# A change to a kernel

A Trainium2 kernel in raw Bass. Each change is traced through the code before it is run; then its result is given, and at the end why.

## The inputs

From the reference program:

~~~python
D_MODEL = 1024
BATCH = 1
SEQ = 1024
DEPTH = 2
N_A_LAYERS = (DEPTH + 1) // 2
N_B_LAYERS = DEPTH // 2
DEEPNORM_ALPHA = (2.0 * DEPTH) ** 0.25
DEEPNORM_BETA = (8.0 * DEPTH) ** -0.25
LN_EPS = 1e-5
RMS_EPS = 1e-5
GLA_HEADS = 4
GLA_DK_TOTAL = D_MODEL // 2
GLA_DV_TOTAL = D_MODEL
GLA_DK = GLA_DK_TOTAL // GLA_HEADS
GLA_DV = GLA_DV_TOTAL // GLA_HEADS
GLA_GATE_RANK = 16
GLA_GATE_TAU = 16.0
GLA_CHUNK = 64
GLA_IN = 2 * GLA_DK_TOTAL + 2 * GLA_DV_TOTAL + GLA_GATE_RANK
SWA_GROUPS = ((128, 1), (512, 4), (2048, 16))
SWA_N_GROUPS = len(SWA_GROUPS)
SWA_HEAD_DIM = 128
SWA_Q_HEADS = 8
SWA_KV_HEADS = 2
SWA_REP = SWA_Q_HEADS // SWA_KV_HEADS
SWA_OUT = SWA_Q_HEADS * SWA_HEAD_DIM
SWA_Q_TOTAL = SWA_N_GROUPS * SWA_OUT
SWA_IN = SWA_Q_TOTAL + SWA_OUT
SWA_KV_HALF = SWA_N_GROUPS * SWA_KV_HEADS * SWA_HEAD_DIM
SWA_KV_TOTAL = 2 * SWA_KV_HALF
SWA_BLOCK = 128
ROPE_THETA = 10000.0
N_MIXERS = 2
RMS_EPS_2 = 1e-6
Q_BLOCK = 128
MAX_POS_OFFSET = 4096
DA_HEADS = 8
def setup_inputs(seed=0):
    out = dict(first_inputs(seed))
    for name, value in second_inputs(seed + 1).items():
        if name != "x":
            out[name + "_2"] = value
    return out
def setup_inputs(seed=0):
    import zlib
    import numpy as np
    out = dict(_drawn_inputs(seed))
    spreads = {}
    factors = {'gla_w_a2': 2.706,
     'gla_b_a2': 6.492,
     'gla_norm_g': 8.0,
     'norm_g0_2': 6.451,
     'lam_q1_2': 7.681,
     'lam_k1_2': 5.957,
     'lam_q2_2': 5.891,
     'lam_k2_2': 8.0,
     'subln_g_2': 6.041,
     'ada_b1_2': 5.0,
     'norm_g1_2': 8.0,
     'q_a_norm_g_2': 8.0,
     'kv_a_norm_g_2': 8.0,
     'final_norm_g_2': 2.965}
    for name, (base, spread) in spreads.items():
        noise = np.random.default_rng([zlib.crc32(name.encode()), seed]).standard_normal(out[name].shape)
        drawn = base * np.exp(spread * noise) if base else spread * noise
        out[name] = __import__('jax').numpy.asarray(drawn.astype(out[name].dtype))
    for name, factor in factors.items():
        out[name] = (out[name] * factor).astype(out[name].dtype)
    return out
~~~

## The kernel

This version passes the check below. Parts that the changes do not touch are left out, as marked.

~~~python
import math
from collections import namedtuple
from contextlib import ExitStack
import numpy as np
import concourse.bass as bass
from concourse import mybir
F32 = mybir.dt.float32
F32R = mybir.dt.float32r
I32 = mybir.dt.int32
ALU = mybir.AluOpType
ACT = mybir.ActivationFunctionType
AX = mybir.AxisListType
P = 128
S = 1024
D = 1024
KT = D // P
NT = S // P
# ... lines 18 to 25 left out
SWA_HEADS, SWA_KV, SWA_GROUPS = 8, 2, ((128, 1), (512, 4), (2048, 16))
DA_HEADS, DA_QK = 8, 64
MLA_HEADS, MLA_Q_LORA, MLA_KV_LORA, MLA_NOPE, MLA_ROPE = 8, 384, 256, 128, 64
LAMBDA_INIT = 0.8 - 0.6 * math.exp(-0.3 * 0)
SLOTS = dict(gate=2, gla=6 * GLA_HEADS, out0=8, swa=SWA_KV * (6 + 16), out1=8, da=4 * DA_HEADS, out2=8,
             mla_in=6 + 8, mla=2 + 8, out3=8)
FIRST, _n = {}, 0
for _name, _count in SLOTS.items():
    FIRST[_name] = _n
    _n += _count
N_SLOTS = _n
# ... lines 37 to 46 left out
        self.x_t, self.w_slots, self.vecs_in, self.ident_in, self.c_in, self.ada_t = (
            d[n] for n in ("x_t", "w_slots", "vecs_in", "ident_in", "c_in", "ada_t"))
# ... lines 49 to 55 left out
def weight_stream(nc, g, block, name, per=2):
    lo, hi = FIRST[name] + 4, min(FIRST[name] + SLOTS[name] + 4, N_SLOTS)
    n_pairs = (hi - lo) // 2
    def loads(sp):
        if n_pairs <= 0:
            return
        with sp.Fori(0, n_pairs) as i:
            for u in range(2):
                sp.wait_ge(g.raw_free, i * 2 + (lo + u - 1))
                sp.dma_start(g.w_raw[:, u, :], g.w_slots[bass.ds(i * 2 + (lo + u), 1), :, :]
                             .rearrange("o p n -> (o p) n")).then_inc(g.raw_full[u], 16)
# ... lines 67 to 69 left out
def pool_product(nc, out, in0, in1, op):
    for c in column_parts(4):
        last = nc.gpsimd.tensor_tensor(out[:, c], in0[:, c], in1[:, c], op)
    return last
def pool_high(nc, out, raw):
    for c in column_parts(2):
        nc.gpsimd.tensor_scalar(out[:, c], raw[:, c], 1.0, 0.0, ALU.mult, ALU.add)
def split_slot(nc, pool, g, base, off):
    u = base % 2
    pool.wait_ge(g.raw_full[u], off * 8 + 16 * (base // 2 + 1))
    pool.wait_ge(g.slot_done, off + (base - 1))
    pool.sem_inc(g.split_begun, 1)
    pool_high(nc, g.w_hi[:, u, :], g.w_raw[:, u, :])
    pool.drain()
    pool_product(nc, g.w_lo[:, u, :], g.w_raw[:, u, :], g.w_hi[:, u, :], ALU.subtract)\
        .then_inc(g.w_ready, 1)
    pool.drain()
    pool.sem_inc(g.raw_free, 1)
def split_slots(nc, pool, g, name):
    lo, hi = FIRST[name] + 2, min(FIRST[name] + SLOTS[name] + 2, N_SLOTS)
# ... lines 90 to 93 left out
def project_half(nc, g, dst, u, half, x_hi, x_lo, k_tiles=range(KT), first_block=0, signal=None, weights=None):
    n = len(k_tiles)
    both_hi, both_lo = weights or (g.w_hi, g.w_lo)
    for j, k in enumerate(k_tiles):
        w_hi = both_hi[:, u, (first_block + j) * P:(first_block + j + 1) * P]
        w_lo = both_lo[:, u, (first_block + j) * P:(first_block + j + 1) * P]
# ... lines 100 to 113 left out
def gate_phase(nc, g):
    s0 = FIRST["gate"]
    with ExitStack() as ctx:
# ... lines 117 to 122 left out
        def _(sp):
            for i in range(4):
                sp.dma_start(g.o_t[:, 2 * i:2 * i + 2, :], g.x_t[2 * i:2 * i + 2].rearrange("k p s -> p k s"))\
                    .then_inc(x_in[i], 16)
                if i < 2:
                    sp.dma_start(g.w_raw[:, i, :], g.w_slots[i]).then_inc(g.raw_full[i], 16)
            sp.dma_start(g.vecs[:, :], g.vecs_in).then_inc(m.const_in, 16)
            sp.dma_start(g.ident[:, :], g.ident_in).then_inc(m.const_in, 16)
            for u in range(2):
                sp.wait_ge(g.raw_free, u + 1)
                sp.dma_start(g.w_raw[:, u, :], g.w_slots[2 + u]).then_inc(g.raw_full[u], 16)
            sp.wait_ge(g.raw_free, s0 + 3)
            sp.dma_start(g.w_raw[:, 0, :], g.w_slots[s0 + 4]).then_inc(g.raw_full[0], 16)
            sp.wait_ge(m.const_in, 32)
        @block.gpsimd
        def _(pool):
            nc.gpsimd.memset(g.ones[:, :], 1.0).then_inc(m.ones_ready, 1)
            for u in range(2):
                pool.wait_ge(g.raw_full[u], 16)
                pool.sem_inc(g.split_begun, 1)
                pool_high(nc, g.w_hi[:, u, :], g.w_raw[:, u, :])
                pool.drain()
                pool_product(nc, g.w_lo[:, u, :], g.w_raw[:, u, :], g.w_hi[:, u, :], ALU.subtract)\
                    .then_inc(g.w_ready, 1)
                pool.drain()
                pool.sem_inc(g.raw_free, 1)
            split_slot(nc, pool, g, s0 + 2, 0)
        @block.tensor
        def _(pe):
            pe.wait_ge(m.ones_ready, 1)
            keep_busy(nc, g, g.pj[:, 0, :], 40)
            pe.wait_ge(g.w_ready, s0 + 1)
# ... lines 155 to 163 left out
            pe.wait_ge(g.w_ready, s0 + 2)
# ... lines 165 to 179 left out
        def _(dve):
            for k in range(KT):
                dve.wait_ge(m.x_hi_ready, k + 1)
                nc.vector.tensor_tensor(g.x_lo[:, k, :], g.o_t[:, k, :], g.x_hi[:, k, :], ALU.subtract).then_inc(m.x_lo_ready, 1)
            dve.wait_ge(m.a_hi_ready, 1)
            nc.vector.tensor_tensor(a_lo[:, 0, :], g.pj[:, 0, :], a_hi[:, 0, :], ALU.subtract).then_inc(m.a_lo_ready, 1)
# ... lines 186 to 190 left out
def gla_phase(nc, g):
    s0 = FIRST["gla"]
    N_ROWS = 48
    with ExitStack() as ctx:
        sb = lambda n, shape, dt=F32: ctx.enter_context(nc.sbuf_tensor(n, shape, dt))
# ... lines 196 to 229 left out
        def _(sp):
# ... lines 231 to 234 left out
            sp.wait_ge(g.raw_free, s0 + 2)
            sp.dma_start(g.w_raw[:, 1, :], g.w_slots[s0 + 3]).then_inc(g.raw_full[1], 16)
            weight_stream(nc, g, block, "gla")(sp)
        @block.tensor
        def _(pe):
            def start_slot(h, j):
                pe.wait_ge(g.w_ready, h * 6 + (s0 + j + 1))
# ... lines 242 to 257 left out
            def out_products(k):
                if k == 0:
                    pe.wait_ge(g.w_ready, s0 + GLA_HEADS * 6 + 2)
# ... lines 261 to 372 left out
        def _(act):
            act.sem_inc(m.ms_read, 1)
# ... lines 375 to 465 left out
        def _(pool):
            split_slot(nc, pool, g, s0 + 1, 0)
            with pool.Fori(0, GLA_HEADS) as h:
# ... lines 469 to 489 left out
                pool_product(nc, qe[:, :], qe[:, :], q_t[:, :], ALU.mult).then_inc(m.qe_ready, 1)
# ... lines 491 to 495 left out
                pool_product(nc, kd_t[:, :], kd_t[:, :], k_t[:, :], ALU.mult).then_inc(m.kdt_ready, 1)
# ... lines 497 to 499 left out
        def _(dve):
# ... lines 501 to 516 left out
            dve.sem_inc(m.head_end, 1)
# ... lines 518 to 542 left out
            for h in range(GLA_HEADS):
# ... lines 544 to 549 left out
                def sub(n):
# ... lines 551 to 557 left out
                    nc.vector.tensor_tensor(d_[:, :, :w // 2], ref, view[:, :, :w // 2], ALU.subtract).then_inc(m.subs, 1)
# ... lines 559 to 586 left out
                nc.vector.tensor_tensor(kd_t[:, :].rearrange("p (n w) -> p n w", w=CHUNK),
                                        last[:, :, CHUNK - 1:CHUNK].broadcast_to([P, CHUNKS, CHUNK]), last,
                                        ALU.subtract).then_inc(m.kde_ready, 1)
# ... lines 590 to 611 left out
                if h == GLA_HEADS - 1:
                    for k in range(GLA_EARLY):
                        dve.wait_ge(m.o_hi_ready, k + 1)
                        nc.vector.scalar_tensor_tensor(out=g.x_lo[:, k, :], in0=g.o_t[:, k, :], scalar=0.5, in1=g.x_hi[:, k, :],
                                                       op0=ALU.mult, op1=ALU.subtract).then_inc(m.o_lo_ready, 1)
# ... lines 617 to 625 left out
                dve.sem_inc(m.head_end, 1)
# ... lines 627 to 637 left out
def last_weights(g, slot):
    free = [g.x_lo[:, r, :] for r in (4, 5, 6)] + [g.x_hi[:, r, :] for r in range(7)]
    return (g.w_hi[:, slot, :], g.w_lo[:, slot, :]) if slot < 2 else tuple(free[2 * (slot - 2):2 * (slot - 2) + 2])
EARLY = {3: (KT - 1, ((0, 0), (0, 1), (1, 0))), 0: (GLA_EARLY, ((0, 0), (0, 1), (1, 0), (1, 1))), 1: (KT - 1, ((0, 0), (0, 1))), 2: (KT - 1, ((0, 0), (0, 1)))}
def out_phase(nc, g, idx):
    s0 = FIRST[f"out{idx}"]
    center, rms, final = idx < 2, idx > 0, idx == 3
    both = center and rms
    first, begun = EARLY[idx]
    to_split = KT if final else first
    split_of = lambda half, k: half * (KT - first) + k - first + 1
    N_ROWS = 24
    with ExitStack() as ctx:
        sb = lambda n, shape, dt=F32: ctx.enter_context(nc.sbuf_tensor(f"out{idx}_" + n, shape, dt))
        n_own = 1 if final else KT - 2
        own_hi, own_lo = sb("w_hi", [P, n_own, S], F32R), sb("w_lo", [P, n_own, S], F32R)
        if idx == 0:
            g.swa_ahead = (own_hi[:, 3, :], own_hi[:, 4, :])
# ... lines 656 to 658 left out
        acc2 = sb("sum2", [P, 2, HALF]) if center else acc
        sq2 = sb("squares2", [P, 2, HALF]) if both else sq
        names = ("hi_ready split unit_done evac sums_ready sq_ready sq_used "
                 + "acc_ready sum_done var_ready rs_ready scaled " * center + "sq2_ready sq2_used acc3_ready " * both
                 + "ss2_done rs2_ready " * rms + "h_scaled " * (rms and not final) + "h_ready x_out " * final
                 + "x_ready x_out hi2_ready lo2_ready " * (not final) + "tables " * center).split()
        m = semaphores(nc, f"out{idx}_", names)
        res_in = [nc.alloc_semaphore(f"out{idx}_res{i}") for i in range(8)]
        block = ctx.enter_context(nc.Block())
        at, t = g.at, g.o_t
        residual = g.x_t if idx == 0 else g.x_res
        cols = (slice(0, HALF), slice(HALF, S))
        bank = lambda b: at[:, b * HALF:(b + 1) * HALF]
        pj_bank = lambda b: g.pj[:, b // 2, cols[b % 2]] if b < 4 else bank(b - 4)
        operand = lambda k: last_operand(g, k) if final else (g.x_hi[:, k, :], g.x_lo[:, k, :])
        BANK = [4, 5, 0, 1, 2, 3, 0, 1, 6, 2, 3, 0, 1, 2, 3, 0] if final else [0, 1] * KT if (1, 0) in begun else [0, 1, 2, 3] * (KT // 2)
        if (1, 0) in begun and not final:
            BANK[KT:] = (2, 3, 0, 1, 0, 1, 2, 3)
        LAST_IN_BANK = [max((j for j in range(n) if BANK[j] == BANK[n]), default=None) for n in range(2 * KT)]
# ... lines 678 to 684 stand in the diff
        PASS_TWO = {11: (0, 1), 12: (2, 3), 13: (4, 5), 14: (6, 7)}
        @block.sync
        def _(sp):
            def load_residual(half):
                for i in range(4):
                    if 2 * i + 1 >= to_split:
                        sp.wait_ge(m.split, split_of(half, 2 * i + 1))
                    sp.dma_start(t[:, 2 * i:2 * i + 2, cols[half]], residual[2 * i:2 * i + 2, :, cols[half]].rearrange("k p s -> p k s"))\
                        .then_inc(res_in[half * 4 + i], 16)
            def load_weights(lo, hi):
                for slot in range(lo, min(hi, N_SLOTS)):
# ... lines 696 to 702 stand in the diff
            if idx == 0:
                for dst, src in ((g.swa_cos, g.swa_cos_in), (g.swa_sin, g.swa_sin_in), (g.swa_band, g.swa_band_in)):
                    sp.dma_start(dst[:, :], src).then_inc(m.tables, 16)
                for b in range(2):
                    sp.dma_start(tmp[b::2, 0, 0:P], g.swa_blocks_in[b * P // 2:(b + 1) * P // 2, :]).then_inc(m.tables, 16)
            elif idx == 1:
                for dst, n in ((g.cos, 0), (g.sin, 1)):
                    sp.dma_start(dst[:, :], g.rope_d[n]).then_inc(m.tables, 16)
            load_weights(s0 + KT + 2, s0 + KT + 4)
            for half in range(2):
                for i in range(4):
                    if final:
# ... lines 715 to 721 left out
            if center:
                sp.wait_ge(m.tables, 80 if idx == 0 else 32)
        @block.gpsimd
        def _(pool):
            def split(slot, hi, lo):
                u = slot % 2
                pool.wait_ge(g.raw_full[u], 16 * (slot // 2 + 1))
                pool.sem_inc(g.split_begun, 1)
                pool_high(nc, hi, g.w_raw[:, u, :])
                pool.drain()
# ... lines 732 to 738 stand in the diff
                    pool.wait_ge(g.slot_done, s0 + u + 1)
                    split(s0 + KT + u, *w_of(u))
                if both:
                    for l, done in ((2, 4), (3, KT)):
                        pool.wait_ge(g.slot_done, s0 + done)
                        split(s0 + KT + l, *g.da_weights[l])
                if idx == 0:
                    pool.wait_ge(g.slot_done, s0 + KT - 1)
                    split(s0 + KT + 2, *g.swa_ahead)
                elif idx == 2:
                    split(s0 + KT + 2, g.mla_ahead_hi[:, 0, :], g.mla_ahead_lo[:, 0, :])
        @block.tensor
        def _(pe):
            def products(dst, w_hi, w_lo, half, k):
                w = slice(k * P, (k + 1) * P)
                x_hi, x_lo = operand(k)
                nc.tensor.matmul(dst, w_hi[:, w], x_hi[:, cols[half]], start=(k == 0), stop=False)
                nc.tensor.matmul(dst, w_hi[:, w], x_lo[:, cols[half]], start=False, stop=False)
                return nc.tensor.matmul(dst, w_lo[:, w], x_hi[:, cols[half]], start=False, stop=(k == KT - 1))
            def unit(half, slot):
                n = half * KT + slot
                if half == 0:
                    pe.wait_ge(g.w_ready, s0 + slot + 1)
                if LAST_IN_BANK[n] is not None:
                    pe.wait_ge(m.evac, LAST_IN_BANK[n] + 1)
                for k in range(first if (half, slot) in begun else 0, KT):
# ... lines 765 to 768 left out
                    mm = products(pj_bank(BANK[n]), *w_of(slot), half, k)
# ... lines 770 to 772 left out
            def first_sum(half):
                if center:
                    pe.wait_ge(m.acc_ready, half + 1)
                    column_sums(acc[:, half, :], bank(2 * half)).then_inc(m.sum_done, 1)
            def second_sum(half):
                pe.wait_ge(m.sums_ready, half + 1)
                column_sums(acc2[:, half, :], bank(2 * half + 1)).then_inc(m.sum_done if center else m.ss2_done, 1)
            def next_slot(half, ks, us=(0,)):
                for k in ks:
                    pe.wait_ge(m.lo2_ready, half * KT + k + 1)
                    for u in us:
                        if k == 0:
                            if half == 0:
                                pe.wait_ge(g.w_ready, s0 + KT + 1 + u)
                            pe.wait_ge(m.evac, UNITS - 3 + 2 * u + half)
                        mm = products(g.pj[:, u, cols[half]], g.w_hi[:, u, :], g.w_lo[:, u, :], half, k)
# ... lines 789 to 814 left out
            elif final:
# ... lines 816 to 826 left out
        def _(act):
# ... lines 828 to 847 left out
            def pass_one(half, k):
                n, x = half * KT + k, t[:, k, cols[half]]
                act.wait_ge(m.scaled, n + 1)
                nc.scalar.activation(x, x, ACT.Identity, bias=vec(g, f"ln_b{idx}", k)).then_inc(m.x_ready, 1)
# ... lines 852 to 891 left out
        def _(dve):
            for half in range(2):
                for k in range(to_split, KT):
                    dve.wait_ge(m.hi_ready, split_of(half, k))
                    nc.vector.scalar_tensor_tensor(out=g.x_lo[:, k, cols[half]], in0=t[:, k, cols[half]], scalar=0.5,
                                                   in1=g.x_hi[:, k, cols[half]], op0=ALU.mult, op1=ALU.subtract).then_inc(m.split, 1)
            def evacuate(n):
# ... lines 899 to 914 left out
                else:
# ... lines 916 to 918 left out
                    if not final:
                        dve.drain()
                        dve.sem_inc(m.x_ready, 1)
            def add_square(n):
                half, k = divmod(n, KT)
                if k >= 1:
# ... lines 925 to 928 left out
                    if k == KT - 1:
                        dve.drain()
                        dve.sem_inc(m.sums_ready, 1)
            def add_square2(k):
                if k >= 1:
# ... lines 934 to 937 left out
                    if k == KT - 1:
                        dve.drain()
                        dve.sem_inc(m.acc3_ready, 1)
# ... lines 941 to 950 left out
            def low(half, k):
                dve.wait_ge(m.hi2_ready, half * KT + k + 1)
                if rms:
                    shift = (idx - 1) * N_ROWS + k
                    nc.vector.scalar_tensor_tensor(out=g.x_lo[:, k, cols[half]], in0=tmp[:, k % 2, :], scalar=g.mod[:, shift:shift + 1],
                                                   in1=g.x_hi[:, k, cols[half]], op0=ALU.add, op1=ALU.subtract).then_inc(m.lo2_ready, 1)
# ... lines 957 to 987 left out
                        nc.vector.scalar_tensor_tensor(out=x, in0=x, scalar=vec(g, "final", k), in1=r, op0=ALU.mult, op1=ALU.mult)\
# ... lines 989 to 1039 left out
def swa_phase(nc, g):
    s0 = FIRST["swa"]
    HEADS = SWA_HEADS // SWA_KV
# ... lines 1043 to 1049 left out
    with ExitStack() as ctx:
        sb = lambda n, shape, dt=F32: ctx.enter_context(nc.sbuf_tensor(n, shape, dt))
# ... lines 1052 to 1098 left out
        def _(sp):
            def load(slot, u):
                sp.wait_ge(g.raw_free, slot + (s0 + 4 - 1))
                sp.dma_start(g.w_raw[:, u, :], g.w_slots[bass.ds(slot + (s0 + 4), 1), :, :].rearrange("o p n -> (o p) n"))\
                    .then_inc(g.raw_full[u], 16)
# ... lines 1104 to 1168 left out
        def _(pe):
            def piece(slot, u, e, *free, dst=proj, weights=None):
                half, q = divmod(e, 4)
                w_hi, w_lo = weights or (g.w_hi[:, u, :], g.w_lo[:, u, :])
                if q == 0:
                    if half == 0:
                        pe.wait_ge(g.w_ready, slot + (s0 + 1))
# ... lines 1176 to 1192 left out
            def alone(kv):
                pending = None
                before = "k"
                if kv == 0:
                    pe.sem_inc(m.half_done, 2)
# ... lines 1198 to 1215 left out
            def head(kv, hh, h, nxt):
# ... lines 1217 to 1226 left out
                def scores(i):
# ... lines 1228 to 1240 left out
                    mm.then_inc(m.s_done, 1)
# ... lines 1242 to 1247 left out
                def weighted(i):
# ... lines 1249 to 1264 left out
                    mm.then_inc(m.pv_done, 1)
                def out_products(k):
                    if k == 0:
                        pe.wait_ge(g.w_ready, s0 + SLOTS["swa"] + 2)
# ... lines 1269 to 1308 left out
        def _(act):
            act.sem_inc(m.pt_evac, 2)
# ... lines 1311 to 1343 left out
            def head(kv, hh, h, nxt):
# ... lines 1345 to 1370 left out
                def take_p(i):
                    w = len(parts(i))
                    act.wait_ge(m.t_done, h * N + (i + 1))
                    act.wait_ge(m.pv_done, h * N + (i + 1))
# ... lines 1375 to 1408 left out
        def _(dve):
# ... lines 1410 to 1412 left out
            dve.sem_inc(m.sm_done, 2)
            dve.sem_inc(m.o_taken, 1)
            dve.sem_inc(m.pv_done, 2)
# ... lines 1416 to 1431 left out
            def head(kv, hh, h, nxt):
                z = hh * 4 + (kv * PER_KV + 9)
                def turn_q(j, half):
                    if nxt:
                        if half == 0:
                            dve.wait_ge(m.s_done, h * N + LAST_OF[j])
                        cosine(j, z + (1 + j), half)
                def shift(i):
# ... lines 1440 to 1448 left out
                    dve.wait_ge(m.s_done, h * N + (i + 1))
# ... lines 1450 to 1458 left out
                def out_low(lo, hi):
                    for k in range(lo, hi):
                        dve.wait_ge(m.o_hi_ready, k + 1)
                        nc.vector.scalar_tensor_tensor(out=g.x_lo[:, k, :], in0=g.o_t[:, k, :], scalar=0.5, in1=g.x_hi[:, k, :],
                                                       op0=ALU.mult, op1=ALU.subtract).then_inc(m.o_lo_ready, 1)
# ... lines 1464 to 1474 left out
                nc.vector.tensor_tensor(spread(lse[:, :]), spread(lse[:, :]), dense(nm[:, :]), ALU.subtract).then_inc(m.lse_ready, 1)
# ... lines 1476 to 1486 left out
                nc.vector.tensor_tensor(ee[:, 0, :], lse_t[0:NT, :], top[:, :], ALU.subtract)
                nc.vector.tensor_tensor(in_order(ee[:, 1, :], d1), by_token(nat[:, 0, :], d1), in_order(top[:, :], d1), ALU.subtract)
                nc.vector.tensor_tensor(in_order(ee[:, 2, :], d2), by_token(nat[:, 1, :], d2), in_order(top[:, :], d2), ALU.subtract)\
# ... lines 1490 to 1512 left out
                dve.wait_ge(m.pv_done, h * N + (N + 2))
# ... lines 1514 to 1521 left out
def da_phase(nc, g):
    s0 = FIRST["da"]
    SCALE = DA_QK ** -0.5
    L, HEADS = 4, DA_HEADS
    with ExitStack() as ctx:
        sb = lambda n, shape, dt=F32: ctx.enter_context(nc.sbuf_tensor("da_" + n, shape, dt))
        own = (slice(0, DA_QK), slice(DA_QK, P))
        cols = (slice(0, HALF), slice(HALF, S))
        q_hi, q_lo, k_hi, k_lo = [sb(n, [P, 2, S], F32R) for n in ("q_hi_", "q_lo_", "k_hi_", "k_lo_")]
# ... lines 1531 to 1537 left out
        names = ("vec_in dots_ready exp_ready half_done j_act j_dve q_swapped k_swapped turned rope_ready hi_ready "
                 "lo_ready vt_done v_ready th_ready s_done nm_ready exps p_ready t_done t_evac pv_done o_evac sq_ready ss_done "
                 "rs_ready ss_taken final o_hi_ready o_lo_ready").split()
        m = semaphores(nc, "da_", names)
        block = ctx.enter_context(nc.Block())
# ... lines 1543 to 1548 left out
        def heads(engine, head):
            head(0, 0, True, False)
            with engine.Fori(0, (HEADS - 2) // 2) as i:
                head(i * 2 + 1, 1, False, False)
                head(i * 2 + 2, 0, False, False)
            head(HEADS - 1, 1, False, True)
        @block.sync
        def _(sp):
# ... lines 1557 to 1562 left out
            def load(hh, l):
                u = l % 2
                sp.wait_ge(g.raw_free, hh * L + (s0 + 4 + l - 1))
                sp.dma_start(g.w_raw[:, u, :], g.w_slots[bass.ds(hh * L + (s0 + 4 + l), 1), :, :].rearrange("o p n -> (o p) n"))\
                    .then_inc(g.raw_full[u], 16)
            def feed(hh):
                swap(hh, 0)
                load(hh, 0)
                swap(hh, 1)
                for l in range(1, L):
                    load(hh, l)
            for l in range(L):
# ... lines 1575 to 1580 stand in the diff
                pool.wait_ge((m.q_swapped, m.k_swapped)[l], hh * 64 + 64)
                pool_product(nc, swp[:, l, :], swp[:, l, :], g.sin[:, :], ALU.mult)
                pool_product(nc, raw[:, l, :], raw[:, l, :], g.cos[:, :], ALU.mult)
                pool.drain()
                pool_product(nc, raw[:, l, :], raw[:, l, :], swp[:, l, :], ALU.add).then_inc(m.rope_ready, 1)
            def prepare(hh):
                split_slot(nc, pool, g, s0 + 2, hh * L)
                rope(hh, 0)
                split_slot(nc, pool, g, s0 + 3, hh * L)
                rope(hh, 1)
                split_slot(nc, pool, g, s0 + 4, hh * L)
                split_slot(nc, pool, g, s0 + 5, hh * L)
            for l, swapped in enumerate((m.q_swapped, m.k_swapped)):
                pool.wait_ge(swapped, 64)
                pool_product(nc, swp[:, l, :], swp[:, l, :], g.sin[:, :], ALU.mult).then_inc(m.turned, 1)
            split_slot(nc, pool, g, s0 + 4, 0)
# ... lines 1597 to 1602 stand in the diff
                l, half = divmod(e, 2)
                u = l % 2
                if ks[0] == 0:
                    if half == 0:
                        pe.wait_ge(g.w_ready, hh * L + (s0 + l + 1))
                    if l == 0:
                        pe.wait_ge(m.j_dve, hh * 2 + (half + 1))
                    else:
                        pe.wait_ge(m.j_act, hh * 6 + (2 * (l - 1) + half + 1) if taken is None else taken)
                for k in ks:
                    w = slice(k * P, (k + 1) * P)
                    nc.tensor.matmul(proj(half), g.w_hi[:, u, w], g.x_hi[:, k, cols[half]], start=(k == 0), stop=False)
                    nc.tensor.matmul(proj(half), g.w_hi[:, u, w], g.x_lo[:, k, cols[half]], start=False, stop=False)
                    mm = nc.tensor.matmul(proj(half), g.w_lo[:, u, w], g.x_hi[:, k, cols[half]], start=False, stop=(k == KT - 1))
# ... lines 1617 to 1626 left out
            def scores(h, u, n):
# ... lines 1628 to 1631 left out
                for half in range(2):
                    for c in range(2):
                        nc.tensor.matmul(bank(c, half), q_hi[own[c], u, tile], k_hi[own[c], u, cols[half]], start=True, stop=False)
                    for c in range(2):
                        nc.tensor.matmul(bank(c, half), q_lo[own[c], u, tile], k_hi[own[c], u, cols[half]], start=False, stop=False)
                    for c in range(2):
                        mm = nc.tensor.matmul(bank(c, half), q_hi[own[c], u, tile], k_lo[own[c], u, cols[half]], start=False, stop=True)
                mm.then_inc(m.s_done, 1)
# ... lines 1640 to 1646 left out
            def output(h, u, n):
# ... lines 1648 to 1655 left out
                mm.then_inc(m.pv_done, 1)
# ... lines 1657 to 1659 left out
            def out_products(k, slots=(0, 1)):
                if k == 0 and 0 in slots:
                    pe.wait_ge(g.w_ready, s0 + HEADS * L + 2)
                    pe.wait_ge(m.j_dve, HEADS * 2 + 2)
                pe.wait_ge(m.o_lo_ready, k + 1)
                w = slice(k * P, (k + 1) * P)
                for slot in slots:
                    nc.tensor.matmul(proj(slot), g.w_hi[:, slot, w], g.x_hi[:, k, cols[0]], start=(k == 0), stop=False)
                    nc.tensor.matmul(proj(slot), g.w_hi[:, slot, w], g.x_lo[:, k, cols[0]], start=False, stop=False)
                    nc.tensor.matmul(proj(slot), g.w_lo[:, slot, w], g.x_hi[:, k, cols[0]], start=False, stop=False)
# ... lines 1670 to 1704 left out
            def first_piece(l, half):
                w_hi, w_lo = g.da_weights[l]
# ... lines 1707 to 1713 left out
            pe.sem_inc(m.half_done, 2)
            pe.wait_ge(g.w_ready, s0 + 4)
# ... lines 1716 to 1730 left out
        def _(act):
            act.sem_inc(m.t_evac, 1)
            act.sem_inc(m.o_evac, 1)
            act.sem_inc(m.exps, 1)
            act.sem_inc(m.pv_done, 1)
# ... lines 1736 to 1759 left out
            def take_p(h, n, j):
                act.wait_ge(m.t_done, h * (2 * NT) + (2 * n + j + 1))
                if j == 0:
                    act.wait_ge(m.pv_done, h * NT + (n + 1))
# ... lines 1764 to 1769 left out
            def take_o(h, half, first):
                act.wait_ge(m.pv_done, h * NT + (4 * half + 5))
                if not (first and half == 0):
                    act.wait_ge(m.final, h * 2 + half)
# ... lines 1774 to 1780 left out
            def out_high(k):
                act.wait_ge(m.final, 2 * k + 2)
# ... lines 1783 to 1816 left out
            act.sem_inc(m.j_act, 4)
# ... lines 1818 to 1831 left out
        def _(dve):
            dve.sem_inc(m.j_dve, 2)
            dve.sem_inc(m.lo_ready, 2)
# ... lines 1835 to 1849 left out
            def low(hh, u, l):
                dve.wait_ge(m.hi_ready, hh * 2 + (l + 1))
                dst, hi, scale = ((q_lo, q_hi, SCALE), (k_lo, k_hi, 1.0))[l]
# ... lines 1853 to 1858 left out
            def negative_max(h, n, c):
                col = 2 * (n % 2) + c
                if c == 0:
                    dve.wait_ge(m.s_done, h * NT + (n + 1))
# ... lines 1863 to 1873 left out
            def final(h, half):
# ... lines 1875 to 1877 left out
                nc.vector.tensor_tensor(o_half(h, half), o_half(h, half), o[:, :], ALU.mult).then_inc(m.final, 1)
            def out_low(k):
                dve.wait_ge(m.o_hi_ready, k + 1)
                nc.vector.scalar_tensor_tensor(out=g.x_lo[:, k, :], in0=g.o_t[:, k, :], scalar=0.5, in1=g.x_hi[:, k, :],
                                               op0=ALU.mult, op1=ALU.subtract).then_inc(m.o_lo_ready, 1)
# ... lines 1883 to 1917 left out
def mla_in_phase(nc, g):
# ... lines 1919 to 1926 left out
    with ExitStack() as ctx:
        sb = lambda n, shape, dt=F32: ctx.enter_context(nc.sbuf_tensor("mla_" + n, shape, dt))
# ... lines 1929 to 1939 left out
        def _(sp):
            for p in range(4, END + 2):
                sp.wait_ge(g.raw_free, s0 + p - 1)
                sp.dma_start(g.w_raw[:, p % 2, :], g.w_slots[s0 + FROM.get(p, p)]).then_inc(g.raw_full[p % 2], 16)
        @block.gpsimd
        def _(pool):
            def turn_pair(j):
                pool.wait_ge(m.pair_swapped, j + 1)
                pool_product(nc, swp[:, j % 2, :], swp[:, j % 2, :], g.sin[:, :], ALU.mult).then_inc(m.pair_turned, 1)
# ... lines 1949 to 1953 left out
            pool_product(nc, swp[:, 0, :], swp[:, 0, :], g.sin[:, :], ALU.mult).then_inc(m.turned, 1)
# ... lines 1955 to 1961 left out
        def _(pe):
# ... lines 1963 to 1988 left out
            for l in range(2, N_L + 1):
                pe.wait_ge(g.w_ready, s0 + l + 1)
# ... lines 1991 to 1999 left out
            for kind, i in ORDER:
                pe.wait_ge(g.w_ready, s0 + POS[kind, i] + 1)
# ... lines 2002 to 2053 left out
        def _(dve):
            def low(l):
                dve.wait_ge(m.hi_ready, l + 1)
                nc.vector.tensor_tensor(g.lat_lo[:, l, :], raw[:, l, :], g.lat_hi[:, l, :], ALU.subtract).then_inc(m.lat_ready, 1)
# ... lines 2058 to 2070 left out
            dve.sem_inc(m.gate_done, 1)
# ... lines 2072 to 2095 left out
def mla_phase(nc, g):
    s0, o0 = FIRST["mla"], FIRST["out3"]
    SCALE = (MLA_NOPE + MLA_ROPE) ** -0.5
    N_Q, N_KV = MLA_Q_LORA // P, MLA_KV_LORA // P
    PAIRS = MLA_HEADS // 2
    with ExitStack() as ctx:
        sb = lambda n, shape, dt=F32: ctx.enter_context(nc.sbuf_tensor("mla_" + n, shape, dt))
        q_hi, q_lo, k_hi, k_lo = (g.x_hi[:, j, :] for j in range(4))
# ... lines 2104 to 2109 left out
        own = (slice(0, MLA_ROPE), slice(MLA_ROPE, P))
# ... lines 2111 to 2130 left out
        def _(sp):
            weight_stream(nc, g, block, "mla")(sp)
            for slot in (4, 5):
                sp.wait_ge(g.raw_free, o0 + slot - 1)
                sp.dma_start(g.w_raw[:, (o0 + slot) % 2, :], g.w_slots[o0 + slot]).then_inc(g.raw_full[(o0 + slot) % 2], 16)
        @block.gpsimd
        def _(pool):
# ... lines 2138 to 2141 left out
            def split_out(slot):
                u = (o0 + slot) % 2
                hi, lo = last_weights(g, slot)
                pool.wait_ge(g.raw_full[u], 16 * ((o0 + slot) // 2 + 1))
                pool.sem_inc(g.split_begun, 1)
                pool_high(nc, hi, g.w_raw[:, u, :])
                pool.drain()
                pool_product(nc, lo, g.w_raw[:, u, :], hi, ALU.subtract).then_inc(g.w_ready, 1)
                pool.drain()
                pool.sem_inc(g.raw_free, 1)
# ... lines 2152 to 2160 left out
        def _(pe):
# ... lines 2162 to 2171 left out
            def scores(h, n):
# ... lines 2173 to 2186 left out
                mm.then_inc(m.s_done, 1)
            def head(h, last):
# ... lines 2189 to 2205 left out
                def output(half):
# ... lines 2207 to 2212 left out
                    mm.then_inc(m.pv_done, 1)
                def out_products(half, slot, rows):
                    if rows[0] == 0:
                        pe.wait_ge(g.w_ready, o0 + slot + 1)
                        pe.wait_ge(m.exps, h * NT + NT - 1 + half)
                    w_hi, w_lo = last_weights(g, slot)
# ... lines 2219 to 2232 left out
                if not last:
                    pe.wait_ge(g.w_ready, h + (s0 + 4))
# ... lines 2235 to 2257 left out
            pe.wait_ge(g.w_ready, s0 + 3)
# ... lines 2259 to 2266 left out
        def _(act):
            def pair_high(j):
                for c in range(2):
                    hi = nc.scalar.copy(pe_both[own[c], 2 * j + c, :], q_pe[own[c], j, :])
                hi.then_inc(m.pe_hi_ready, 1)
            def take_q(h):
                act.wait_ge(m.proj_done, h * 2 + 1)
                nc.scalar.copy(q_hi, q_bank).then_inc(m.hi_ready, 1)
# ... lines 2275 to 2280 left out
            def head(i, u, last):
                h = i * 2 + u
                def take_p(n):
                    if n % 4 == 0:
                        act.wait_ge(m.pv_done, h * 2 + n // 4)
# ... lines 2286 to 2320 left out
        def _(dve):
            dve.sem_inc(m.o_taken, 1)
# ... lines 2323 to 2330 left out
            def lower_k(h):
                dve.wait_ge(m.hi_ready, h * 2 + 2)
                nc.vector.tensor_tensor(k_lo, k_bank, k_hi, ALU.subtract).then_inc(m.lo_ready, 1)
            def head(i, u, last, first):
                h = i * 2 + u
                def lower_p(n):
                    for r in (2 * n, 2 * n + 1):
                        dve.wait_ge(m.pt_high, h * R + (r + 1))
                        nc.vector.tensor_tensor(quarter(pt_lo, r), by_tile(turn(r)), quarter(pt_hi, r), ALU.subtract).then_inc(m.pt_evac, 1)
                def out_low(i, c):
                    k = min(i, KT - 1)
                    dve.wait_ge(m.o_hi_ready, i + 1)
                    hi, lo = last_operand(g, k)
                    nc.vector.scalar_tensor_tensor(out=lo[:, c], in0=g.o_t[:, k, c], scalar=0.5, in1=hi[:, c], op0=ALU.mult, op1=ALU.subtract)\
                        .then_inc(m.o_lo_ready, 1)
                def take_output(half):
                    dve.wait_ge(m.pv_done, h * 2 + (half + 1))
                    o = g.o_t[:, bass.ds(h, 1), cols[half]].rearrange("p o s -> p (o s)")
                    nc.vector.tensor_tensor(o, o, out, ALU.mult).then_inc(m.o_taken, 1)
                for n in range(NT + 2):
# ... lines 2351 to 2354 left out
                    if n < NT:
                        b = n % 2
                        dve.wait_ge(m.s_done, h * NT + (n + 1))
# ... lines 2358 to 2362 left out
                    if n == 1:
                        dve.wait_ge(m.vh_ready, h + 1)
                        nc.vector.tensor_tensor(v_lo[:, :, :].rearrange("p t d -> p (t d)"), v_bank,
                                                v_hi[:, :, :].rearrange("p t d -> p (t d)"), ALU.subtract).then_inc(m.v_ready, 1)
# ... lines 2367 to 2389 left out
def drain_stream(nc, g, name):
    last = min((FIRST[name] + SLOTS[name] if name else 0) + 4, N_SLOTS)
    with nc.Block() as block:
        @block.sync
        def _(sp):
            for u in range(2):
                sp.wait_ge(g.raw_full[u], 16 * (last // 2))
def build(nc, d, stop=None):
    g = Program(d)
    ctx = ExitStack()
    with ctx:
        sb = lambda n, shape, dt=F32: ctx.enter_context(nc.sbuf_tensor(n, shape, dt))
        sem = lambda n: ctx.enter_context(nc.semaphore(n))
        g.x_hi, g.x_lo = sb("x_hi", [P, KT, S], F32R), sb("x_lo", [P, KT, S], F32R)
        g.w_hi, g.w_lo = sb("w_hi", [P, 2, S], F32R), sb("w_lo", [P, 2, S], F32R)
        g.w_raw = sb("w_raw", [P, 2, S])
# ... lines 2406 to 2408 left out
        g.pj = ctx.enter_context(nc.psum_tensor("pj", [P, 2, S], F32))
        g.at = ctx.enter_context(nc.psum_tensor("at", [P, 2 * S], F32))
        g.raw_full = [sem("raw_full0"), sem("raw_full1")]
        g.raw_free, g.split_begun, g.w_ready, g.slot_done = (sem(n) for n in ("raw_free", "split_begun", "w_ready", "slot_done"))
# ... lines 2413 to 2416 left out
        with ExitStack() as gla:
            g.b = gla.enter_context(nc.sbuf_tensor("gate_cumsum", [P, GLA_HEADS, S], F32))
            g.level_mask = gla.enter_context(nc.sbuf_tensor("level_mask", [P, len(LEVELS) + 1, P], F32))
# ... lines 2420 to 2425 left out
        with ExitStack() as swa:
            own = lambda n, width: swa.enter_context(nc.sbuf_tensor(n, [P, width], F32))
            g.swa_cos, g.swa_sin, g.swa_band, g.swa_blocks = own("swa_cos", S), own("swa_sin", S), own("swa_band", 6 * P), own("swa_blocks", P)
# ... lines 2429 to 2431 left out
            swa_phase(nc, g)
        if stop == "swa":
            return drain_stream(nc, g, "swa")
        g.cos, g.sin = sb("rope_cos", [P, S]), sb("rope_sin", [P, S])
        g.neg_lambda, g.subln = sb("neg_lambda", [P, 1]), sb("subln_scaled", [P, 1])
        with ExitStack() as da_weights:
            own = lambda n: da_weights.enter_context(nc.sbuf_tensor("da_" + n, [P, 2, S], F32R))
            g.q_hi, g.q_lo, g.k_hi, g.k_lo = own("q_hi"), own("q_lo"), own("k_hi"), own("k_lo")
        g.da_weights = {2: (g.q_hi[:, 1, :], g.k_lo[:, 1, :]), 3: (g.q_lo[:, 1, :], g.k_hi[:, 1, :])}
        out_phase(nc, g, 1)
        if stop == "out1":
            return drain_stream(nc, g, "out1")
        nc.clear_and_free_semaphores(sorted(set(free) - set(nc.free_semaphores)))
        nc.all_engine_barrier()
        da_phase(nc, g)
        if stop == "da":
            return drain_stream(nc, g, "da")
        with ExitStack() as ahead:
            own = lambda n, rows, dt: ahead.enter_context(nc.sbuf_tensor("mla_ahead_" + n, [P, rows, S], dt))
            own("below", 17, F32)
            g.mla_ahead_hi, g.mla_ahead_lo = own("hi", 1, F32R), own("lo", 1, F32R)
        out_phase(nc, g, 2)
        if stop == "out2":
            return drain_stream(nc, g, "out2")
        g.k_pe_hi, g.k_pe_lo = sb("mla_k_pe_hi", [P, S], F32R), sb("mla_k_pe_lo", [P, S], F32R)
        with ExitStack() as mla:
            g.lat_hi, g.lat_lo = (mla.enter_context(nc.sbuf_tensor(n, [P, 5, S], F32R)) for n in ("mla_latents_hi", "mla_latents_lo"))
            with ExitStack() as front:
                g.q_pe = front.enter_context(nc.sbuf_tensor("mla_q_pe", [P, MLA_HEADS // 2, S], F32))
# ... lines 2461 to 2468 left out
def layout(inputs):
# ... lines 2470 to 2479 left out
    at = FIRST["gla"]
# ... lines 2481 to 2483 left out
    slots[FIRST["out0"]:FIRST["out0"] + 8] = slots_of(a["gla_w_out"][0])
# ... lines 2485 to 2487 left out
    at = FIRST["swa"]
# ... lines 2489 to 2494 left out
    slots[FIRST["out1"]:FIRST["out1"] + 8] = slots_of(a["swa_w_out"][0])
    w_da = slots_of(a["w_in0_2"])
    for h in range(DA_HEADS):
        for l in range(4):
            slots[FIRST["da"] + 4 * h + l] = w_da[l * DA_HEADS + h]
    slots[FIRST["out2"]:FIRST["out2"] + 8] = slots_of(a["w_out0_2"])
    w, n_l, at = a["w_in1_2"], MLA_Q_LORA + MLA_KV_LORA, FIRST["mla_in"]
# ... lines 2502 to 2505 left out
    at = FIRST["mla"]
# ... lines 2507 to 2512 left out
    slots[FIRST["out3"]:FIRST["out3"] + 8] = slots_of(a["w_out1_2"])
# ... lines 2514 to 2523 left out
    for name, v_ in (("b_a2", a["gla_b_a2"]), ("gla_norm", a["gla_norm_g"]), ("ln_g0", a["ln_g"][0]), ("ln_b0", a["ln_b"][0]),
                     ("ln_g1", a["ln_g"][1]), ("ln_b1", a["ln_b"][1]), ("norm_g0", a["norm_g0_2"]), ("ada_b0", a["ada_b0_2"]),
                     ("subln", a["subln_g_2"]), ("norm_g1", a["norm_g1_2"]), ("ada_b1", a["ada_b1_2"]),
                     ("q_a_norm", a["q_a_norm_g_2"]), ("kv_a_norm", a["kv_a_norm_g_2"]), ("final", a["final_norm_g_2"])):
# ... lines 2528 to 2569 left out
~~~

## The check

Each version is built for the chip and then run in the instruction-level simulator with its race detector on. The run must end, and the outputs must be finite and agree with the reference within bounds. A version can fail by a data race, a semaphore race, a deadlock, NaN or inf, wrong values, a read of memory that it has not written, or a refusal by the build. The simulator fills memory that was never written with NaN and refuses most reads of bytes that still belong to an earlier tile.

## Change 1, to the kernel above

~~~diff
--- before.py
+++ after.py
@@ -678,7 +678,8 @@
         if final:
             w_of = lambda k: last_weights(g, k) if k < KT - 1 else (own_hi[:, 0, :], own_lo[:, 0, :])
         else:
-            w_of = lambda k: (g.w_hi[:, k, :], g.w_lo[:, k, :]) if k < 2 else (own_hi[:, k - 2, :], own_lo[:, k - 2, :])
+            own = (0, 2, 1, 3, 4, 5) if idx == 2 else range(KT - 2)
+            w_of = lambda k: (g.w_hi[:, k, :], g.w_lo[:, k, :]) if k < 2 else (own_hi[:, own[k - 2], :], own_lo[:, own[k - 2], :])
         UNITS = 2 * KT
         IDLE = {0: {5: 4, 6: 7}, 1: {7: 7}, 2: {7: 6}, 3: {}}[idx]
         PASS_ONE = {10: (0, 1), 11: (2, 3), 12: (4, 5), 13: (6, 7)}
@@ -696,7 +697,7 @@
                     sp.wait_ge(g.raw_free, slot - 1)
                     sp.dma_start(g.w_raw[:, slot % 2, :], g.w_slots[slot]).then_inc(g.raw_full[slot % 2], 16)
             load_residual(0)
-            if not final:
+            if idx < 2:
                 load_weights(s0 + 4, s0 + 6)
             load_residual(1)
             load_weights(s0 + 6, s0 + KT + 2)
@@ -732,7 +733,7 @@
                 pool_product(nc, lo, g.w_raw[:, u, :], hi, ALU.subtract).then_inc(g.w_ready, 1)
                 pool.drain()
                 pool.sem_inc(g.raw_free, 1)
-            for k in range(4 if final else 2, KT):
+            for k in range(4 if rms and not center else 2, KT):
                 split(s0 + k, *w_of(k))
             if not final:
                 for u in range(2):
@@ -1575,6 +1576,10 @@
                 load(0, l)
             with sp.Fori(0, HEADS - 1) as i:
                 feed(i + 1)
+            for u in range(2):
+                slot = FIRST["out2"] + 4 + u
+                sp.wait_ge(g.raw_free, slot - 1)
+                sp.dma_start(g.w_raw[:, u, :], g.w_slots[slot]).then_inc(g.raw_full[u], 16)
         @block.gpsimd
         def _(pool):
             def rope(hh, l):
@@ -1597,6 +1602,17 @@
             split_slot(nc, pool, g, s0 + 5, 0)
             with pool.Fori(0, HEADS - 1) as i:
                 prepare(i + 1)
+            pool.wait_ge(m.s_done, (HEADS - 1) * NT)
+            pool.wait_ge(m.pv_done, (HEADS - 1) * NT + 1)
+            for u, (hi, lo) in enumerate(((q_hi[:, 0, :], k_lo[:, 0, :]), (q_lo[:, 0, :], v[:, 0, :, :].rearrange("p t d -> p (t d)").bitcast(F32R)))):
+                slot = FIRST["out2"] + 2 + u
+                pool.wait_ge(g.raw_full[u], 16 * (slot // 2 + 1))
+                pool.sem_inc(g.split_begun, 1)
+                pool_high(nc, hi, g.w_raw[:, u, :])
+                pool.drain()
+                pool_product(nc, lo, g.w_raw[:, u, :], hi, ALU.subtract).then_inc(g.w_ready, 1)
+                pool.drain()
+                pool.sem_inc(g.raw_free, 1)
         @block.tensor
         def _(pe):
             def piece(hh, e, ks, taken=None):
~~~

### Trace

1. The hunks.
- H1, `out_phase`: for `idx == 2`, `w_of(2..7)` takes rows (0, 2, 1, 3, 4, 5) of `own_hi`/`own_lo`.
- H2: `load_weights(s0 + 4, s0 + 6)` runs only for `idx < 2`; touches `w_raw`, `raw_free`, `raw_full`.
- H3: the Pool split loop starts at 4 when `rms and not center`; touches `w_ready`, `raw_free`, `split_begun`.
- H4, `da_phase` SP: two loads, slots `FIRST["out2"] + 4 + u`, into `w_raw[:, u]`.
- H5, `da_phase` Pool: waits on `s_done`, `pv_done`, then two splits of slots `FIRST["out2"] + 2 + u` into `q_hi[:, 0]`/`k_lo[:, 0]` and `q_lo[:, 0]`/`v[:, 0]`.

2. Slot numbers. gate 0, gla 2 (24 slots), out0 26, swa 34 (44 slots), out1 78, da 86, out2 118, mla_in 126, mla 140, out3 150. `rms and not center` is true for idx 2 and 3; idx 3 already started at 4, idx 0 and 1 still start at 2. Only out2 changes.

3. `raw_free` and the loads. `raw_free` rises once per split in slot order, so it reads p + 1 after slot p. `load(hh, l)` loads slot 90 + 4·hh + l; the last, hh = 7, l = 3, is slot 121 and waits for 120. H4 loads 122 after `raw_free` ≥ 121 and 123 after ≥ 122. Buffer 0 holds slot 120, whose split gives 121; buffer 1 holds 121, whose split gives 122. Each increment follows `pool.drain()`, so the raw reads are complete. In out2, `load_weights(s0 + 6, ...)` starts at 124 and waits for 123, given by the split of 122 there. No slot is loaded twice or skipped.

4. `raw_full` and the splits. `prepare(7)` splits 88 + 28 = 116 through 119. H5 splits 120 (u = 0, wait 16·61 = 976) and 121 (u = 1, wait 976). Slots 0, 2, ..., 120 are 61 loads on `raw_full[0]`: 976. Can a later load help to meet that wait? Load 122 is issued only after split 120 has raised `raw_free`. Closed. In out2 the split of 122 waits for 992. Is there a cycle? Loads 120 and 121 need only `prepare(7)`; H5 needs PE progress in heads 6 and 7, which need `w_ready` from `prepare`, earlier on the Pool queue. No cycle in the printed lines.

5. `w_ready`. After H5 it reads 122. In out2 `unit(0, 2)` waits `s0 + slot + 1` = 121 and `unit(0, 3)` 122, both met. `out_products` in da waits `s0 + HEADS * L + 2` = 120, the exact value after slot 119; the later increments come from the same engine behind drains. out2 splits 122 to 125 and continues with 126 as before. The counts agree.

6. Write after read on the head buffers. `heads` gives head 6 parity 0 and head 7 parity 1. `s_done` rises once per `scores`; no preload is printed and `negative_max` waits `h * NT + (n + 1)`, so 56 means head 6, n = 7, is complete. That increment sits on the last matmul, and the Trainium skill, page "PSUM — Partial Sum Buffer", states that matmuls start and complete in program order and that an engine-attached increment fires on completion. So `q_hi`, `q_lo`, `k_lo` row 0 are free. `pv_done` has a preload of 1 (`act.sem_inc(m.pv_done, 1)`); `take_o` waits `h * NT + 4 * half + 5`, i.e. 9 after eight outputs; 57 means all of head 6's outputs are complete. `v[:, 0]` is free if its first index is the parity; its declaration (lines 1531 to 1537) is left out. No head 8 refills parity 0: `feed` and `prepare` stop at 7.

7. Legality of the new Pool operands. All are SBUF. `q_hi`, `q_lo`, `k_lo` are F32R like `w_hi`. The `v` view is bitcast to F32R; with NT·P = 1024 columns it matches `w_raw[:, u, :]` if `v` is a 4-byte [P, 2, NT, P] tensor, which is not printed. No new allocation, so no space sum.

8. Who writes what out2 reads. `w_of(2)` is `own_hi[:, 0]`, `own_lo[:, 0]`; `w_of(3)` is row 2 of each. In out2 the splits of k = 4..7 write rows 1, 3, 4, 5, and slot 126, 127 go to `w_of(0)`, `w_of(1)`. No printed instruction writes rows 0 and 2 under the names `out2_w_hi`, `out2_w_lo`. The data must arrive by address overlap with da's freed tensors. Is the overlap consistent? Both phases allocate after `subln_scaled`. A row is 4 KiB; da lays out `q_hi` at rows 0-1, `q_lo` 2-3, `k_hi` 4-5, `k_lo` 6-7, later tensors from 8. out2 lays `own_hi` at 0-5 and `own_lo` at 6-11. So `own_hi[0]` = `q_hi[0]`, `own_lo[0]` = `k_lo[0]`, `own_hi[2]` = `q_lo[0]`, `own_lo[2]` = row 8, which is `v[:, 0]` only if `v` is declared next. Three of four match on printed lines; the fourth rests on the omitted lines. Bytes are therefore probably right.

9. Does the reading name own those bytes? The simulator refuses most reads of bytes that still belong to an earlier tile. The existing hand-overs need a test. `g.da_weights` = rows 1, 7 and 3, 5, written in out1 through `da_q_hi`, `da_k_lo` and so on; `first_piece` reads `w_hi, w_lo = g.da_weights[l]`, the same handles that wrote. da names its own tensors `q_hi_` etc., separate objects. `g.swa_ahead` is `own_hi[:, 3]`, `own_hi[:, 4]` of out0, kept in `g` so that a later phase can use the writer's handle. `g.mla_ahead_hi` is likewise kept in `g`. In each printed case the handle travels with the data. H5 differs: the writer is `da_q_hi_`, `da_k_lo_`, `da_q_lo_`, `v`; the reader is a fresh tensor `out2_w_hi`/`out2_w_lo`, allocated after da's `ExitStack` closed. No handle is passed through `g`.

10. Following it. `begun` for idx 2 is ((0, 0), (0, 1)); these use `g.w_hi`, `g.w_lo`. Then `unit(0, 2)` passes its `w_ready` wait at once and issues `nc.tensor.matmul(dst, w_hi[:, w], x_hi[:, cols[half]], start=(k == 0), ...)` with `w_hi` = `out2_w_hi[:, 0, 0:128]`. Those bytes were last written as `da_q_hi_`. Writes to rows 1, 3, 4, 5 of `out2_w_hi` do not touch row 0. This is a read of an earlier tensor's bytes, on every schedule.

11. Remaining places. out2's splits of k = 4..7 write rows 1, 3, 4, 5 and 7, 9, 10, 11, disjoint from rows 0, 2, 6, 8; before the change the same phase already overwrote all twelve rows, so the phase boundary orders them no differently. The removed splits carried only `raw_full` waits, reproduced in H5; the removed loads carried `raw_free` waits, reproduced in H4. Loads 122 and 123 may be in flight at the end of da's block; their completion is waited on by out2's splits before any read.

12. Weighing. Semaphore counts, ordering and legality close on the printed lines. The fault met first is step 10: the PE reads rows 0 and 2 of `out2_w_hi`/`out2_w_lo`, never written under those names, certain on every schedule. A wrong position of `v` would give wrong values only later. A build refusal of the bitcast remains a smaller possibility. The forecast is a refused read of another tensor's bytes.

Verdict before the run: it reads memory that it has not written, or goes out of bounds (chance of passing: 24 in 100).

### Result

The version read memory that it had not written, or went out of bounds.

~~~text
RuntimeError: Attempt to read data for sbuf tensor out2_w_hi (id: 99) accessed memory that's potentially conflicting with
  - da_q_hi_ (line 1528, 
~~~

## Trying a fix

Steps 9 and 10 found this: the refused read names `out2_w_hi` (id 99), over bytes of `da_q_hi_` (line 1528); the message is cut there. A repair must pass all four written handles through `g`, as `g.da_weights` does, so that `w_of(2)` and `w_of(3)` read them.

~~~diff
--- before.py
+++ after.py
@@ -680,5 +680,6 @@
         else:
             own = (0, 2, 1, 3, 4, 5) if idx == 2 else range(KT - 2)
-            w_of = lambda k: (g.w_hi[:, k, :], g.w_lo[:, k, :]) if k < 2 else (own_hi[:, own[k - 2], :], own_lo[:, own[k - 2], :])
+            w_of = lambda k: (g.w_hi[:, k, :], g.w_lo[:, k, :]) if k < 2 else g.out2_ahead[k - 2] if idx == 2 and k < 4 \
+                else (own_hi[:, own[k - 2], :], own_lo[:, own[k - 2], :])
         UNITS = 2 * KT
         IDLE = {0: {5: 4, 6: 7}, 1: {7: 7}, 2: {7: 6}, 3: {}}[idx]
@@ -1605,5 +1606,6 @@
             pool.wait_ge(m.s_done, (HEADS - 1) * NT)
             pool.wait_ge(m.pv_done, (HEADS - 1) * NT + 1)
-            for u, (hi, lo) in enumerate(((q_hi[:, 0, :], k_lo[:, 0, :]), (q_lo[:, 0, :], v[:, 0, :, :].rearrange("p t d -> p (t d)").bitcast(F32R)))):
+            g.out2_ahead = ((q_hi[:, 0, :], k_lo[:, 0, :]), (q_lo[:, 0, :], v[:, 0, :, :].rearrange("p t d -> p (t d)").bitcast(F32R)))
+            for u, (hi, lo) in enumerate(g.out2_ahead):
                 slot = FIRST["out2"] + 2 + u
                 pool.wait_ge(g.raw_full[u], 16 * (slot // 2 + 1))
~~~

The products of slots 2 and 3 now read the tensors that the Pool wrote, and the remaining splits use rows 1, 3, 4 and 5, so the reading name owns its bytes. No count and no space total changes. The risk is `v[:, 0]`: its declaration is left out, and if it does not lie on the idle row 2 of `out2_w_lo`, a tensor of out2 could overwrite it. The choice of rows makes that place likely. Chance of passing: 82 in 100.

The patched version was refused by the build.

~~~text
DOES NOT COMPILE: [INTERNAL_ERROR] [NCC_INLA001] Unhandled exception with message: === BIR verification failed ===
Reason: Instruction output is consumed by FP32r matmult I-13188 but is not rounded to FP32r
Instruction: I-11757
Opcode: TensorCopy
Instruction Source: (TensorCopy: I-11757)Source Kernel "kernel:"File "kernel.py",line 1777
Output index: 0
Argument AP:
Access Pattern: [[2048,128],[1,512]]
Offset: 0
Memory Location: {da_v}@SB<0,182144>(128x8192)#Internal DebugInfo: <da_v||[128, 2, 8, 128]>
~~~

### A second try, on top of the first

The first fault no longer shows, but the patch fell short: its handle was one the build rejects, and the refused read had hidden this. The build says that `da_v` ([128, 2, 8, 128]) is consumed by an FP32r matmult while a `TensorCopy` (line 1777) writes it unrounded. `g.out2_ahead` gave slot 3's low half as `v[:, 0]` bitcast to F32R, so `products` made that consumer; the bitcast does not round da's own copy into `v`. A repair needs an F32R home for that half. `k_hi[:, 0, :]` is one and is free after the same `s_done` wait; retyping `v` would rest on left-out lines. It lies on row 4 of `own_hi`, so the four later splits must leave own_hi 0, 2, 4 and own_lo 0 alone.

~~~diff
--- before.py
+++ after.py
@@ -679,7 +679,10 @@
             w_of = lambda k: last_weights(g, k) if k < KT - 1 else (own_hi[:, 0, :], own_lo[:, 0, :])
         else:
-            own = (0, 2, 1, 3, 4, 5) if idx == 2 else range(KT - 2)
-            w_of = lambda k: (g.w_hi[:, k, :], g.w_lo[:, k, :]) if k < 2 else g.out2_ahead[k - 2] if idx == 2 and k < 4 \
-                else (own_hi[:, own[k - 2], :], own_lo[:, own[k - 2], :])
+            if idx == 2:
+                rest = g.out2_ahead + ((own_hi[:, 1, :], own_lo[:, 2, :]), (own_hi[:, 3, :], own_lo[:, 3, :]),
+                                       (own_hi[:, 5, :], own_lo[:, 4, :]), (own_lo[:, 1, :], own_lo[:, 5, :]))
+            else:
+                rest = tuple((own_hi[:, r, :], own_lo[:, r, :]) for r in range(KT - 2))
+            w_of = lambda k: (g.w_hi[:, k, :], g.w_lo[:, k, :]) if k < 2 else rest[k - 2]
         UNITS = 2 * KT
         IDLE = {0: {5: 4, 6: 7}, 1: {7: 7}, 2: {7: 6}, 3: {}}[idx]
@@ -1606,5 +1609,5 @@
             pool.wait_ge(m.s_done, (HEADS - 1) * NT)
             pool.wait_ge(m.pv_done, (HEADS - 1) * NT + 1)
-            g.out2_ahead = ((q_hi[:, 0, :], k_lo[:, 0, :]), (q_lo[:, 0, :], v[:, 0, :, :].rearrange("p t d -> p (t d)").bitcast(F32R)))
+            g.out2_ahead = ((q_hi[:, 0, :], k_lo[:, 0, :]), (q_lo[:, 0, :], k_hi[:, 0, :]))
             for u, (hi, lo) in enumerate(g.out2_ahead):
                 slot = FIRST["out2"] + 2 + u
~~~

All four early halves now lie in F32R tensors, and no matmul reads `da_v` as FP32r. Rows 0, 2, 4 and 6 of the common range stay untouched, and the other eight rows hold the four later slots, each half once. Counts and space are unchanged. The 56 on `s_done` frees `k_hi` as it frees `k_lo`. What remains is a left-out line that uses `own_hi` or `own_lo` directly, or a fault not yet reached. Chance of passing: 85 in 100.

The patched version passed the check.

The run confirms the patched version as a whole, not on a chip. For the halves in `q_hi`, `q_lo` and `k_lo` the Pool writes the same bytes as in the change and the matmul reads the same rows, so there the patch only changes the name of the read and quiets the first refusal. Of the four early halves only the fourth moves, from `v[:, 0]` to `k_hi[:, 0]`, which removes the FP32r operand that try 1 had made. `v` gives up its part, so `pv_done` ≥ 57, which guarded `v[:, 0]`, now orders more than needed. Try 2's "the refused read had hidden this" is false: the change's `w_of` named `own_lo`, so try 1's patch made `v` an FP32r operand. "No longer shows" was untested, since the build stopped first. Try 1's "must pass all four" fails for `v`, whose place its forecast guessed.

## Why change 1 failed

One rule decides change 1, and a second one stopped try 1's patch. The first comes from the check's description and the first message: most reads under one tensor's name are refused in the simulator while the bytes still belong to an earlier tensor. In the passing kernel, `split(s0 + k, *w_of(k))` from k = 2 wrote each row under the name that reads it.

The second rule comes from the build, as its message puts it for a `TensorCopy`: the output of such an instruction that an FP32r matmul consumes has to be rounded to FP32r. A bitcast of the view does not alter the other writers of the tensor. The refused instruction is not a Pool split, since it is a `TensorCopy` and a split consists of `tensor_scalar` and `tensor_tensor`. Before the change and in the change as first run, `products` read only tensors declared F32R, which protected these lines from the second rule.

On a chip the first rule likely has no counterpart: with 4 KiB rows, `q_hi[0]`, `q_lo[0]`, `k_lo[0]` sit at rows 0, 2, 6, where out2 reads. That `v[:, 0]` is row 8 depends on unprinted lines (not run).

The trace in hindsight. Steps 9 and 10 decided it and hold: the data crossed the phase boundary by address while its handle did not. The slot numbers and the values 976, 992, 56, 57 recount correctly.

Steps 6, 7 and 8 rested on the unprinted declaration of `v`; step 9's reading of `g.swa_ahead` rested on unprinted uses. The first build message later gave its shape, [128, 2, 8, 128], which fits the index and the column count that steps 6 and 7 assumed. Step 12 kept a build refusal of the bitcast as a smaller possibility. It came once the matmul read `v` under its own name, and for the writers of `v`, not for the view's shape.

The patched version no longer depends on where `v` lies: its four early halves are rows 0, 6, 2 and 4 of the range that step 8 lays out from printed lines, and its other splits use rows 1, 3, 5 and 7 to 11.

To carry over. When a write moves into an earlier phase and the data is meant to survive by address overlap, check that the later read goes through the same tensor handle as the write, not through a freshly allocated tensor at the same address. Then check that every writer of that tensor, the earlier phase's own included, meets what the new reader asks of its dtype.
